# A change to a kernel

A Trainium2 kernel in raw Bass. Each change is traced through the code before it is run; then its result is given, and at the end why.

## The inputs

From the reference program:

~~~python
D_MODEL = 1024
BATCH = 1
SEQ = 1024
DEPTH = 2
DEC_BATCH = 8
DEC_SEQ = 1
PAST_LEN = 1024
PAGE_SIZE = 128
S5_WIDTH = D_MODEL // 2
S5_GROUP = 16
S5_GROUPS = S5_WIDTH // S5_GROUP
S5_STATE = 64
MLSTM_WIDTH = D_MODEL - S5_WIDTH
MLSTM_HEAD_DIM = 128
MLSTM_HEADS = MLSTM_WIDTH // MLSTM_HEAD_DIM
MLSTM_CHUNK = 64
ATT_HEAD_DIM = 128
ATT_HEADS = D_MODEL // ATT_HEAD_DIM
ATT_KV_HEADS = 2
ATT_GROUP = ATT_HEADS // ATT_KV_HEADS
ATT_WIDTH = ATT_HEADS * ATT_HEAD_DIM
IDX_HEADS = 8
IDX_DIM = 64
TOPK_MAX = 256
Q_BLOCK = 128
D_FF = 4 * D_MODEL
EPS = 1e-6
IN0_SIZES = (S5_WIDTH, MLSTM_WIDTH, MLSTM_WIDTH, MLSTM_WIDTH, MLSTM_WIDTH, MLSTM_HEADS, MLSTM_HEADS)
IN1_SIZES = (ATT_WIDTH, ATT_KV_HEADS * ATT_HEAD_DIM, ATT_KV_HEADS * ATT_HEAD_DIM, IDX_HEADS * IDX_DIM, IDX_DIM, IDX_HEADS)
IN0_WIDTH = sum(IN0_SIZES)
IN1_WIDTH = sum(IN1_SIZES)
kernel_name = "hybrid_s5_mlstm_dsa_decoder_step"
~~~

The reference program's inputs, by name, type and shape:

~~~text
x_prompt: float32 [1, 1024, 1024]
x_sample: float32 [8, 1, 1024]
state_s5_re: float32 [8, 32, 64]
state_s5_im: float32 [8, 32, 64]
state_mlstm_c: float32 [8, 4, 128, 128]
state_mlstm_n: float32 [8, 4, 128]
state_mlstm_m: float32 [8, 4]
cache_k: float32 [80, 128, 2, 128]
cache_v: float32 [80, 128, 2, 128]
cache_kidx: float32 [80, 128, 64]
page_table: int32 [8, 8]
norm_mix: float32 [2, 1024]
norm_mlp: float32 [2, 1024]
norm_final: float32 [1024]
w_in0: float32 [1024, 2568]
s5_lam_re: float32 [32, 64]
s5_lam_im: float32 [32, 64]
s5_log_dt: float32 [32]
s5_b_re: float32 [32, 64, 16]
s5_b_im: float32 [32, 64, 16]
s5_c_re: float32 [32, 16, 64]
s5_c_im: float32 [32, 16, 64]
s5_d: float32 [512]
w_glu: float32 [512, 512]
b_glu: float32 [512]
b_igate: float32 [4]
b_fgate: float32 [4]
w_out0: float32 [1024, 1024]
w_in1: float32 [1024, 2120]
w_out1: float32 [1024, 1024]
w_up: float32 [2, 1024, 4096]
w_down: float32 [2, 4096, 1024]
~~~

## The kernel

This version passes the check below. Parts that the changes do not touch are left out, as marked.

~~~python
import math
from contextlib import ExitStack
import concourse.bass as bass
import concourse.mybir as mybir
F32 = mybir.dt.float32
F32R = mybir.dt.float32r
I32 = mybir.dt.int32
ALU = mybir.AluOpType
ACT = mybir.ActivationFunctionType
AX_X = mybir.AxisListType.X
P = 128
D = 1024
KT = D // P
T = 1024
B = 8
N = T + B
CHUNKS = 3
CH = N // CHUNKS
# ... lines 19 to 25 left out
SC = 8
NC = T // SC
# ... lines 28 to 32 left out
DH = 128
# ... lines 34 to 48 left out
        self.sem = ctx.enter_context(nc.semaphore(name))
        self.base = 0
    def at(self, n):
        return n + self.base
    def passed(self, n):
        self.base += n
class Tiles:
    pass
class Machine:
    def __init__(self, ctx, nc, ins, outs):
# ... lines 59 to 65 left out
        self.inv_rms = sb("inv_rms", [P, N])
# ... lines 67 to 82 left out
        def signal(name):
            return Signal(ctx, nc, name)
        self.w_loaded0 = signal("w_loaded0")
        self.w_loaded1 = signal("w_loaded1")
        self.unit_done = signal("unit_done")
        self.set_free = signal("set_free")
# ... lines 89 to 101 left out
        self.x_back = signal("x_back")
        self.evac_a = signal("evac_a")
        self.evac_b = signal("evac_b")
        self.pe_a = signal("pe_a")
        self.pe_b = signal("pe_b")
        self.pe_c = signal("pe_c")
        self.pe_d = signal("pe_d")
        self.pe_e = signal("pe_e")
        self.act_a = signal("act_a")
        self.act_b = signal("act_b")
        self.act_c = signal("act_c")
        self.act_d = signal("act_d")
        self.act_e = signal("act_e")
        self.turned = signal("turned")
        self.applied = signal("applied")
        self.outer_done = signal("outer_done")
        self.key_alone = signal("key_alone")
        self.smp_keys = signal("smp_keys")
        self.smp_turned = signal("smp_turned")
        self.smp_rows = signal("smp_rows")
        self.smp_sum = signal("smp_sum")
        self.norms_in = signal("norms_in")
        self.state_out = signal("state_out")
        self.stage_in = [signal(f"stage_in{i}") for i in range(4)]
        self.dve_a = signal("dve_a")
        self.dve_b = signal("dve_b")
# ... lines 128 to 133 stand in the diff
        self.dma_a = signal("dma_a")
        self.dma_b = signal("dma_b")
        self.dma_c = signal("dma_c")
        self.dma_d = signal("dma_d")
        self.dma_e = signal("dma_e")
        self.dma_f = signal("dma_f")
        self.dma_g = signal("dma_g")
        self.dma_h = signal("dma_h")
        self.ring_out = [signal("ring_out0"), signal("ring_out1")]
        self.side_done = signal("side_done")
        self.side_free = [signal("side_free0"), signal("side_free1")]
        self.e_set = signal("e_set")
        self.u_clear = signal("u_clear")
        self.u_in = signal("u_in")
        self.k_out = signal("k_out")
        self.mt_in = signal("mt_in")
        self.scanned = signal("scanned")
        self.turned_back = signal("turned_back")
        self.s0_placed = signal("s0_placed")
        self.o_gated = signal("o_gated")
        self.y_out = signal("y_out")
        self.fin_set = signal("fin_set")
        self.page_in = [signal(f"page_in{b}") for b in range(B)]
    def tile(self, stack, name, shape, side="left"):
        return stack.enter_context(self.nc.sbuf_tensor(f"{name}{self.layer}", shape, F32, side=side))
def place_wide(m, name="proj", rows=20):
    m.proj = m.tile(m.right, name, [P, rows, N], side="right")
# ... lines 161 to 208 left out
def token_cols(n):
    return slice(n * CH, (n + 1) * CH)
def phase_load_x(m):
    nc = m.nc
    place_wide(m, "x_rows")
    x_tok = m.proj[:, 0:KT, 0:T]
    x_smp = m.proj[0:B, 8, 0:D]
    sq = m.proj[:, 9, 0:D]
    ssq = m.row_stat[:, 0]
    w_in = m.ins["w_in0"].rearrange("(k p) n -> p k n", p=P)
    with nc.Block() as block:
# ... lines 220 to 270 left out
        def _(dve):
            V = nc.vector
            V.memset(m.inv_rms[:, 0:1], 0.0).then_inc(m.set_free.sem, 2)
            V.memset(m.inv_rms[:, 1:2], 0.0).then_inc(m.unit_done.sem, 2)
            V.memset(m.inv_rms[:, 2:3], 0.0).then_inc(m.w_split.sem, 2)
# ... lines 276 to 285 left out
    m.unit_done.passed(2)
# ... lines 287 to 303 left out
def split_unit(pool, m, slot, j):
    w_loaded = m.w_loaded1 if slot else m.w_loaded0
    pool.wait_ge(w_loaded.sem, w_loaded.at(16 * j + 16))
    pool.wait_ge(m.unit_done.sem, m.unit_done.at(2 * j + slot - 1))
# ... lines 308 to 315 left out
        last = m.nc.gpsimd.tensor_tensor(parts(lo[:, k]), x[:, k], hi[:, k], ALU.subtract)
    return last
def product_parts(nc, out, w_hi, w_lo, x_hi, x_lo, first, last):
    for n, (w, x) in enumerate(((w_hi, x_hi), (w_hi, x_lo), (w_lo, x_hi))):
        for c in range(CHUNKS):
            ins = nc.tensor.matmul(out[c], parts(w), parts(x[:, token_cols(c)]), start=first and n == 0,
                                   stop=last and n == 2)
    return ins
def unit_matmuls(pe, m, slot, j, x_hi, x_lo, ready=None):
    banks = [m.ps[3 * slot + c][:, 0:CH] for c in range(CHUNKS)]
    pe.wait_ge(m.w_split.sem, m.w_split.at(2 * j + slot + 1))
    pe.wait_ge(m.set_free.sem, m.set_free.at(2 * j + slot + 1))
    for k in range(KT):
        if ready:
            ready(k)
        last = product_parts(m.nc, banks, m.w_hi[:, slot, k, :], m.w_lo[:, slot, k, :], x_hi[:, k], x_lo[:, k],
                             k == 0, k == KT - 1)
    last.then_inc(m.unit_done.sem, 1)
def units_passed(m, n):
    m.w_loaded0.passed(16 * (n // 2))
    m.w_loaded1.passed(16 * (n // 2))
    for s in (m.unit_done, m.set_free, m.w_split):
# ... lines 338 to 340 left out
def low_tile(dve, m, x_hi, x_lo, gain, k, before=0):
# ... lines 342 to 344 left out
def square_tile(act, m, k, before=0):
    if k >= 3:
        act.wait_ge(m.sq_used.sem, m.sq_used.at(before * (KT - 1) + k - 2))
    m.nc.scalar.activation(m.sq[k % 2] if k else m.inv_rms[:], m.resid[:, k, :], ACT.Square).then_inc(m.sq_done.sem, 1)
def add_square(dve, m, k, before=0):
    dve.wait_ge(m.sq_done.sem, m.sq_done.at(before * KT + k + 1))
    if k:
        dve.drain()
        m.nc.vector.tensor_tensor(m.inv_rms[:], m.inv_rms[:], m.sq[k % 2], ALU.add).then_inc(m.sq_used.sem, 1)
# ... lines 354 to 358 left out
def last_tile_act(act, m, gain):
# ... lines 360 to 362 left out
    m.nc.scalar.activation(m.inv_rms[:], m.inv_rms[:], ACT.Sqrt).then_inc(m.inv_done.sem, 1)
def last_tile_dve(dve, m, gain):
    low_tile(dve, m, m.x_hi, m.x_lo, gain, KT - 1)
    add_square(dve, m, KT - 1)
    for c in range(CHUNKS):
        dve.wait_ge(m.ssq_done.sem, m.ssq_done.at(c + 1))
        ins = m.nc.vector.tensor_scalar(m.inv_rms[:, token_cols(c)], m.ps[6 + c % 2][:, 0:CH], 1.0 / D, EPS, ALU.mult, ALU.add)
# ... lines 370 to 372 left out
    m.nc.vector.reciprocal(m.inv_rms[:], m.inv_rms[:]).then_inc(m.mean_set.sem, 1)
    dve.wait_ge(m.inv_done.sem, m.inv_done.at(1))
def first_units(pe, m):
    nc = m.nc
    tile_ready = norm_ready(pe, m)
    def ready(k):
        if k == KT - 2:
            pe.wait_ge(m.sq_used.sem, m.sq_used.at(KT - 1))
            for c in range(CHUNKS):
                if c == 2:
                    pe.wait_ge(m.mean_part.sem, m.mean_part.at(1))
                nc.tensor.matmul(m.ps[6 + c % 2][:, 0:CH], m.ones[:], m.inv_rms[:, token_cols(c)], start=True, stop=True
# ... lines 385 to 395 left out
def tile_final(eng, m, u):
    eng.wait_ge(m.set_free.sem, m.set_free.at(u + 3))
# ... lines 398 to 400 left out
        self.at = 0
# ... lines 402 to 418 left out
    at = a.at
# ... lines 420 to 456 left out
def side_schedule():
    at = {}
# ... lines 459 to 466 left out
    for b, slot in enumerate(((11, 6), (12, 1), (12, 6), (13, 3), (15, 5), (16, 0), (16, 4), (17, 1))):
        put(*slot, "swap_in", b)
    for b, slot in enumerate(((12, 3), (13, 0), (13, 5), (14, 0), (16, 2), (16, 7), (17, 4), (17, 7))):
        put(*slot, "swap_out", b)
    for i, slot in enumerate(((14, 4), (14, 6), (15, 0), (15, 1), (15, 2), (17, 2), (17, 5), (17, 6), (18, 1), (18, 4),
# ... lines 472 to 479 left out
    return at, order, {task: n for n, task in enumerate(order)}
def phase_in0(m):
# ... lines 482 to 499 left out
    def bank(*task):
# ... lines 501 to 513 left out
    with nc.Block() as block:
# ... lines 515 to 540 left out
        def _(sp):
            def load(u):
                load_unit(sp, m, u % 2, u // 2, w_in[:, :, u * P:u * P + P])
            def store(u):
                if u < 16:
                    sp.wait_ge(m.set_free.sem, m.set_free.at(u + 3))
                else:
                    sp.wait_ge(m.o_gated.sem, m.o_gated.at(u - 15))
                dst = m.s5_dram[u * P:(u + 1) * P] if u < 4 else m.ml_dram[:, u - 4]
                sp.dma_start(dst, m.ring[u % 2][:]).then_inc(m.ring_out[u % 2].sem, 16)
# ... lines 551 to 554 left out
            for part, name in enumerate(("re", "im")):
# ... lines 556 to 558 left out
            for at, name in enumerate(("re", "im", "re")):
                sp.dma_start(s.s0_rows[:, :, GS * at:GS * at + GS],
                             m.ins["state_s5_" + name].rearrange("(a b) g s -> (b g) a s", a=2)).then_inc(m.dma_c.sem, 16)
            for part, name in enumerate(("re", "im")):
# ... lines 563 to 567 left out
            with nc.allow_non_contiguous_dma("16 bytes a row"):
# ... lines 569 to 578 left out
            for slot in range(2):
                sp.wait_ge(m.ring_out[slot].sem, m.ring_out[slot].at(16 * units // 2))
        @block.tensor
        def _(pe):
# ... lines 583 to 588 left out
            def lam():
                begin("lam", 0)
                pe.wait_ge(m.dma_a.sem, m.dma_a.at(80))
                for part in range(2):
                    last = nc.tensor.transpose(bank("lam", 0)[:, G * part:G * part + G], s.lam_rows[:, part, :],
                                               m.ident[0:G, 0:G])
                last.then_inc(m.side_done.sem, 1)
            def s0():
                begin("s0", 0)
                pe.wait_ge(m.dma_c.sem, m.dma_c.at(48))
                for turned in range(2):
                    for a in range(2):
                        last = nc.tensor.transpose(bank("s0", 0)[:, P * (2 * turned + a):P * (2 * turned + a) + P],
                                                   s.s0_rows[:, a, GS * turned:GS * turned + P], m.ident[:])
                last.then_inc(m.side_done.sem, 1)
            def c(part):
                begin("c", part)
                pe.wait_ge(m.dma_b.sem, m.dma_b.at(64))
                for t in range(4):
                    last = nc.tensor.transpose(bank("c", part)[:, P * t:P * t + P], s.c_rows[:, part, t, :], m.ident[:])
                last.then_inc(m.side_done.sem, 1)
            def et(i):
                begin("et", i)
                pe.wait_ge(m.e_set.sem, m.e_set.at(i + 1))
                for n in range(QUAD):
                    last = nc.tensor.transpose(bank("et", i)[:, P * n:P * n + P], s.e[:, QUAD * i + n], m.ident[:])
                last.then_inc(m.side_done.sem, 1)
            def k(half):
                begin("k", half)
                pe.wait_ge(m.e_set.sem, m.e_set.at(G // QUAD))
                for n in range(G // 2):
                    g = half * (G // 2) + n
                    last = nc.tensor.matmul(bank("k", half)[:, GC * n:GC * n + GC], s.e[:, g], s.ct0[:, g], start=True, stop=True)
                last.then_inc(m.side_done.sem, 1)
            def m1(i):
# ... lines 624 to 627 left out
                for n, g in enumerate(range(*tri[i])):
                    last = nc.tensor.matmul(bank("m1", i)[:, UW * n:UW * n + UW], s.et[:, g], s.u[:, g], start=True, stop=True)
                last.then_inc(m.side_done.sem, 1)
            def swap_in(b):
                begin("swap_in", b)
                both_freed(pe, "m1", (QUAD * b + QUAD - 1) // 3)
                nc.tensor.matmul(bank("swap_in", b).rearrange("p (g n) -> p g n", g=QUAD), s.swap, s.bp[:, quad(b), 1:1 + NC],
                                 start=True, stop=True).then_inc(m.side_done.sem, 1)
            def swap_out(b):
                begin("swap_out", b)
                pe.wait_ge(m.scanned.sem, m.scanned.at(b + 1))
                nc.tensor.matmul(bank("swap_out", b).rearrange("p (g n) -> p g n", g=QUAD), s.swap, s.bp[:, quad(b), 1:1 + NC],
                                 start=True, stop=True).then_inc(m.side_done.sem, 1)
            def y(i):
# ... lines 642 to 646 left out
                for n, g in enumerate(range(*tri[i])):
                    out = bank("y", i)[:, YW * n:YW * n + YW]
# ... lines 649 to 651 left out
            def final(_):
                begin("fin", 0)
                pe.wait_ge(m.turned_back.sem, m.turned_back.at(G // QUAD))
                out = bank("fin", 0)
# ... lines 656 to 673 left out
            for u in range(2, units):
                def beside(step, u=u):
                    for kind, i in side_at.get((u, step), ()):
# ... lines 677 to 679 left out
            pe.wait_ge(m.set_free.sem, m.set_free.at(units + 1))
            for step in range(KT):
                last = product_parts(nc, [m.ps[chunk][0:36, 0:CH] for chunk in range(CHUNKS)], m.last_hi[:, step],
                                     m.last_lo[:, step], m.x_hi[:, step], m.x_lo[:, step], step == 0, step == KT - 1)
            last.then_inc(m.pe_a.sem, 1)
        @block.scalar
        def _(act):
# ... lines 687 to 698 left out
            def load_u():
                act.wait_ge(m.ring_out[0].sem, m.ring_out[0].at(32))
                act.wait_ge(m.ring_out[1].sem, m.ring_out[1].at(32))
                act.wait_ge(m.u_clear.sem, m.u_clear.at(1))
                for step in range(SC):
                    rows = slice(P - GC * step - GC, P - GC * step)
                    act.dma_start(s.u[rows, :, 0:NC], by_channel[:, :, NC * step:NC * step + NC]).then_inc(m.u_in.sem, 16)
                act.dma_start(s.u[P - GC:P, :, NC + 1:YW], by_channel[:, :, T:N]).then_inc(m.u_in.sem, 16)
                act.dma_start(s.u[0:GC, :, YW:UW], by_channel[:, :, T:N]).then_inc(m.u_in.sem, 16)
            def et(i):
                done(act, "et", i)
                nc.scalar.copy(s.et[:, quad(i)].rearrange("p g n -> p (g n)"), bank("et", i)).then_inc(free("et", i), 1)
            def k(half):
                done(act, "k", half)
                nc.scalar.copy(s.kall[:, half * (G // 2):(half + 1) * (G // 2)].rearrange("p g c -> p (g c)"),
                               bank("k", half)[:, 0:G // 2 * GC]).then_inc(free("k", half), 1)
# ... lines 715 to 721 left out
            def m1(i):
                done(act, "m1", i)
                g0, g1 = tri[i]
                nc.scalar.copy(s.bp[:, g0:g1, 1:BW], bank("m1", i)[:, 0:UW * (g1 - g0)].rearrange("p (g n) -> p g n", n=UW)
# ... lines 726 to 730 left out
            def y(i):
                done(act, "y", i)
                g0, g1 = tri[i]
                nc.scalar.copy(s.u[:, g0:g1, 0:YW], bank("y", i)[:, 0:YW * (g1 - g0)].rearrange("p (g n) -> p g n", n=YW)
                               ).then_inc(free("y", i), 1)
                for half in range(2):
                    g = slice(half * (G // 2), (half + 1) * (G // 2))
                    if g0 < g.stop <= g1:
                        both_freed(act, "y", i)
                        for step in range(SC):
                            act.dma_start(y_channel[:, g, NC * step:NC * step + NC], s.u[GC * step:GC * step + GC, g, 0:NC]
                                          ).then_inc(m.y_out.sem, 16)
                        act.dma_start(y_channel[:, g, T:N], s.u[0:GC, g, NC + 1:YW]).then_inc(m.y_out.sem, 16)
            def final(_):
                done(act, "fin", 0)
                out = bank("fin", 0)
                nc.scalar.copy(fin[0:G, 0:P], out[0:G, 0:P])
                nc.scalar.copy(fin[:, P:3 * P], out[:, P:3 * P]).then_inc(m.fin_set.sem, 1)
                act.wait_ge(m.fin_set.sem, m.fin_set.at(1))
                for part, name in enumerate(("re", "im")):
# ... lines 751 to 755 left out
            def gate(u):
                act.wait_ge(m.set_free.sem, m.set_free.at(u + 3))
# ... lines 758 to 760 left out
            for u in range(2, units):
                for step in range(KT):
                    for kind, i in side_at.get((u, step), ()):
# ... lines 764 to 770 left out
        def _(dve):
# ... lines 772 to 782 left out
            V.tensor_copy(m.inv_rms[:, 0:512], m.ps[6][:])
            V.tensor_copy(m.inv_rms[:, 512:T], m.ps[7][:]).then_inc(m.evac_a.sem, 1)
            dve.wait_ge(m.mean_part.sem, m.mean_part.at(2))
            V.tensor_copy(m.inv_rms[:, T:N], m.ps[6][:, 0:B]).then_inc(m.evac_a.sem, 1)
            V.drain()
            def evac(u):
                dve.wait_ge(m.unit_done.sem, m.unit_done.at(u + 1))
                if u >= 2:
                    dve.wait_ge(m.ring_out[u % 2].sem, m.ring_out[u % 2].at(16 * (u // 2)))
                out = m.ring[u % 2]
                for c in range(CHUNKS):
                    src, r, dst = m.ps[3 * (u % 2) + c][:, 0:CH], m.inv_rms[:, token_cols(c)], out[:, token_cols(c)]
                    if u < 4:
                        w = CH // SC if c < 2 else NC - 2 * (CH // SC)
                        c0 = c * (CH // SC)
                        if c == 2:
                            V.tensor_tensor(out[:, T:N], src[:, SC * w:CH], r[:, SC * w:CH], ALU.mult)
                        dst = out[:, 0:T].rearrange("p (s c) -> p c s", s=SC)[:, c0:c0 + w, :]
                        src, r = (t[:, 0:SC * w].rearrange("p (c s) -> p c s", s=SC) for t in (src, r))
                    last = V.tensor_tensor(dst, src, r, ALU.mult)
                last.then_inc(m.set_free.sem, 1)
# ... lines 804 to 815 left out
            def angles():
                done(dve, "lam", 0)
                V.tensor_copy(s.lam, bank("lam", 0)[:, 0:2 * G].rearrange("p (a g) -> p a g", a=2)).then_inc(free("lam", 0), 1)
# ... lines 819 to 897 left out
            def samples():
                done(dve, "s0", 0)
                rows = bank("s0", 0).rearrange("p (t b g) -> p t b g", t=2, b=B)
# ... lines 901 to 942 left out
            def c_first():
                done(dve, "c", 0)
                done(dve, "c", 1)
                rows = [bank("c", part).rearrange("p (g c) -> p g c", g=G) for part in range(2)]
# ... lines 947 to 952 left out
            def c_quad(i):
                rows = [bank("c", part).rearrange("p (g c) -> p g c", g=G)[:, quad(i)] for part in range(2)]
# ... lines 955 to 992 left out
            def rotate(b):
# ... lines 994 to 996 left out
                V.tensor_tensor(t, bank("swap_in", b).rearrange("p (g n) -> p g n", g=QUAD), table_quad(1, b), ALU.mult
# ... lines 998 to 1004 left out
                for g in range(QUAD * b, QUAD * b + QUAD):
                    row = s.bp[:, g, 1:1 + NC]
                    last = V.tensor_tensor_scan(row, s.size[:, g:g + 1].to_broadcast([P, NC]), row, 0.0, ALU.mult, ALU.add)
                last.then_inc(m.scanned.sem, 1)
            def rotate_back(b):
# ... lines 1010 to 1012 left out
                V.tensor_tensor(t, bank("swap_out", b).rearrange("p (g n) -> p g n", g=QUAD), table_quad(1, b), ALU.mult
# ... lines 1014 to 1076 left out
            for c in range(CHUNKS):
                for rows in (slice(0, 4), slice(32, 36)):
                    V.tensor_tensor(m.gates[rows, 0, token_cols(c)], m.ps[c][rows, 0:CH], m.inv_rms[rows, token_cols(c)], ALU.mult)
# ... lines 1080 to 1097 left out
    for slot, q in enumerate(m.side_free):
        q.passed(len([n for n in range(len(side_order) - 1) if n % 2 == slot]))
    for q in m.ring_out:
# ... lines 1101 to 1149 left out
def phase_ml_front(m):
# ... lines 1151 to 1162 left out
    with nc.Block() as block:
        @block.sync
        def _(sp):
# ... lines 1166 to 1172 left out
            with nc.allow_non_contiguous_dma("32 bytes a row"):
# ... lines 1174 to 1189 left out
        def _(act):
# ... lines 1191 to 1197 left out
            def tanh(k):
                act.wait_ge(m.dve_b.sem, m.dve_b.at(k + 1))
                nc.scalar.activation(inner[:, k], inner[:, k], ACT.Tanh, scale=cubic * math.sqrt(2 / math.pi)
# ... lines 1201 to 1204 left out
            nc.scalar.activation(s.tmp, s.tmp, ACT.Exp, scale=-1.0).then_inc(m.act_c.sem, 1)
# ... lines 1206 to 1213 left out
            def gate(o):
                act.wait_ge(m.pe_a.sem, m.pe_a.at(o + 1))
                for c in range(CHUNKS):
                    last = nc.scalar.activation(gated[:, o, token_cols(c)], m.ps[3 * (o % 2) + c][:, 0:CH], ACT.Sigmoid,
                                                bias=m.b_glu[:, o:o + 1], scale=0.5)
# ... lines 1219 to 1222 left out
            nc.scalar.copy(s.pack[0:4], s.ig[:, 0:T])
            nc.scalar.activation(s.pack[64:68], s.mask[:, 0:T], ACT.Exp)
            nc.scalar.activation(s.pack[96:100], s.mx[:, 0:T], ACT.Exp, scale=-1.0)
# ... lines 1226 to 1305 left out
        def _(pe):
            def rows(o, k):
                for c in range(CHUNKS):
                    last = nc.tensor.matmul(m.ps[3 * (o % 2) + c][:, 0:CH], w_glu[:, k, o * P:(o + 1) * P],
                                            y[:, k, token_cols(c)], start=(k == 0), stop=(k == 3))
# ... lines 1311 to 1343 left out
def phase_ml_chunks(m):
    nc = m.nc
    s = m.ml
    scale = DH ** -0.5
    ps_a, ps_s, ps_v, ps_k = m.ps[0], m.ps[1], m.ps[2], m.ps[3]
    W = DH + 1
    heads = lambda bank: bank[:].rearrange("p (h t) -> p h t", h=MH)
# ... lines 1351 to 1359 left out
    with nc.Block() as block:
# ... lines 1361 to 1482 left out
        def _(act):
            for c in range(NMC):
# ... lines 1485 to 1495 left out
                nc.scalar.copy(s.v_ext[c % 2][:, :, 0:DH], heads(ps_v)).then_inc(m.act_b.sem, 1)
# ... lines 1497 to 1499 left out
                if c == 0:
                    act.wait_ge(m.smp_turned.sem, m.smp_turned.at(2))
                    nc.scalar.copy(s.n_rows[0:B * MH, 1], v_bank[0:B * MH, 0:P]).then_inc(m.act_e.sem, 1)
            act.wait_ge(m.mean_part.sem, m.mean_part.at(1))
            nc.scalar.copy(s.n_rows[0:MH, 0], ps_a[0:MH, 0:P]).then_inc(m.act_e.sem, 1)
# ... lines 1505 to 1528 left out
        def _(dve):
            V = nc.vector
            def weigh(c):
                dve.wait_ge(m.pe_b.sem, m.pe_b.at(c + 1))
                dve.wait_ge(m.pool_a.sem, m.pool_a.at(c + 1))
                V.scalar_tensor_tensor(s.probs[c % 2], heads(ps_s), scale, s.probs[c % 2], ALU.mult, ALU.mult
# ... lines 1535 to 1592 left out
            V.scalar_tensor_tensor(s.kw, k, scale, s.bc_s[:, 1], ALU.mult, ALU.mult).then_inc(m.smp_keys.sem, 1)
# ... lines 1594 to 1629 left out
def phase_out(m, w_name, layer):
# ... lines 1631 to 1636 left out
    with nc.Block() as block:
# ... lines 1638 to 1657 left out
        def _(act):
            for k in range(KT):
                nc.scalar.copy(parts(x_hi[:, k]), m.normed[:, k]).then_inc(m.tiles_ready.sem, 1)
# ... lines 1661 to 1684 left out
def add_unit(dve, m, slot, u, tile):
    nc = m.nc
    dve.wait_ge(m.unit_done.sem, m.unit_done.at(u + 1))
    for c in range(CHUNKS):
        x = m.resid[:, bass.ds(tile, 1), token_cols(c)].rearrange("p a n -> p (a n)")
        last = nc.vector.tensor_tensor(x, m.ps[3 * slot + c][:, 0:CH], x, ALU.add)
    last.then_inc(m.set_free.sem, 1)
def phase_mlp(m, layer):
# ... lines 1693 to 1701 left out
    with nc.Block() as block:
# ... lines 1703 to 1753 left out
        def _(act):
            last_tile_act(act, m, m.g_mlp[layer])
            with act.Fori(0, FF_GROUPS * KT // 2) as i:
                for slot in range(2):
# ... lines 1758 to 1762 left out
                    nc.scalar.copy(parts(x), m.relu[slot]).then_inc(m.act_a.sem, 1)
# ... lines 1764 to 1771 left out
        def _(dve):
# ... lines 1773 to 1778 left out
            def rectify(g, j, slot, first=False):
                u = j * 2 + slot
                dve.wait_ge(m.unit_done.sem, m.unit_done.at(g * per_group + u + 1))
                if not first:
                    dve.wait_ge(m.dve_b.sem, m.dve_b.at(g * KT + u - 1))
                for c in range(CHUNKS):
                    last = nc.vector.scalar_tensor_tensor(m.relu[slot][:, token_cols(c)], m.ps[3 * slot + c][:, 0:CH], 0.0,
                                                          m.inv_rms[:, token_cols(c)], ALU.max, ALU.mult)
                last.then_inc(m.dve_a.sem, 1)
                dve.wait_ge(m.dve_a.sem, m.dve_a.at(g * KT + u + 1))
                nc.vector.memset(m.mark[:], 0.0).then_inc(m.set_free.sem, 1)
# ... lines 1790 to 1819 left out
def phase_final(m):
# ... lines 1821 to 1824 left out
    m.sq = [m.inv_rms[:], m.tile(m.left, "y_sq", [P, N])[:]]
# ... lines 1826 to 1832 left out
    with nc.Block() as block:
# ... lines 1834 to 1844 left out
        def _(pe):
# ... lines 1846 to 1858 left out
            for t in range(n_out):
                last = nc.tensor.matmul(m.ps[6][0:rows(t), t:t + 1], m.inv_rms[:, t * P:t * P + rows(t)], m.ones[:, 0:1],
# ... lines 1861 to 1899 left out
Q_UNITS, KV_UNITS, QI_UNITS = 8, 4, 4
def score_width(i):
    return P * (i + 1)
def l1_tiles(m):
# ... lines 1904 to 1908 left out
    at = 2 * N + KT * (IDIM + IH)
# ... lines 1910 to 1922 left out
    s.q_s = x.take(B, AH)
# ... lines 1924 to 1927 left out
    s.after = x.take(TB)
# ... lines 1929 to 1936 left out
    s.before = x.take(B, PAGES, parts=SB)
# ... lines 1938 to 1954 left out
def phase_in1(m):
# ... lines 1956 to 1962 left out
    with nc.Block() as block:
# ... lines 1964 to 1981 left out
        def _(pe):
# ... lines 1983 to 1986 left out
            pe.wait_ge(m.set_free.sem, m.set_free.at(units + 1))
            for k in range(KT):
                last = product_parts(nc, [m.ps[c][0:M, 0:CH] for c in range(CHUNKS)], m.last_hi[:, k], m.last_lo[:, k],
# ... lines 1990 to 2001 left out
        def _(dve):
            last_tile_dve(dve, m, m.g_mix[1])
            for u in range(units):
                dve.wait_ge(m.unit_done.sem, m.unit_done.at(u + 1))
                for c in range(CHUNKS):
                    last = nc.vector.tensor_tensor(m.proj[:, QIT + u, token_cols(c)], m.ps[3 * (u % 2) + c][:, 0:CH],
                                                   m.inv_rms[:, token_cols(c)], ALU.mult)
                last.then_inc(m.set_free.sem, 1)
            dve.wait_ge(m.pe_a.sem, m.pe_a.at(1))
            for c in range(CHUNKS):
                nc.vector.tensor_tensor(m.proj[0:M, KI, token_cols(c)], m.ps[c][0:M, 0:CH],
                                        m.inv_rms[0:M, token_cols(c)], ALU.mult)
# ... lines 2014 to 2020 left out
def phase_rows(m):
# ... lines 2022 to 2024 left out
    x = m.proj
# ... lines 2026 to 2082 left out
def phase_index(m):
    nc = m.nc
    s = m.l1
    x = m.proj
# ... lines 2087 to 2093 left out
    with nc.Block() as block:
# ... lines 2095 to 2149 left out
        def _(act):
            for n, (i, h) in enumerate(steps):
# ... lines 2152 to 2160 left out
        def _(dve):
# ... lines 2162 to 2197 left out
            for n, (i, h) in enumerate(steps):
# ... lines 2199 to 2232 left out
def phase_topk(m):
# ... lines 2234 to 2258 left out
    s.q_rows = q_rows
    w_in = m.ins["w_in1"].rearrange("(k p) n -> p k n", p=P)
    w_out = m.ins["w_out1"].rearrange("(k p) n -> p k n", p=P)
    units = Q_UNITS + KV_UNITS
    limits = news[:, 256:256 + TB]
    base = news[:, 272:272 + TB].bitcast(I32)
    next_bit = news[:, 288:320].bitcast(I32)
    n_blocks = TB + 1
    n_pages = m.ins["cache_k"].shape[0]
    BITS = 31
    def unit_steps(step):
        if step < 0:
            return range(0, 6)
        if step < first_turn - 1:
            return range(3 * step + 6, min(3 * step + 9, KT * Q_UNITS))
        return range(KT * Q_UNITS + 2 * (step - first_turn + 1), KT * Q_UNITS + 2 * (step - first_turn + 2))
    def unit_banks(u):
        at = 3 * (u % 2) if u < Q_UNITS else 0
        return [m.ps[at + c][:, 0:CH] for c in range(CHUNKS)]
    ended = {}
    for step in range(-1, BITS):
        for n in unit_steps(step):
            if n % KT == KT - 1:
                ended[step + 1] = n // KT
    with nc.Block() as block:
        @block.sync
        def _(sp):
# ... lines 2286 to 2292 stand in the diff
                    page = sp.value_load(s.table[0:1, b * PAGES + j:b * PAGES + j + 1], min_val=0, max_val=n_pages - 1)
                    if j == 0 and b >= 2:
                        sp.wait_ge(m.pe_b.sem, m.pe_b.at(KVH * (b - 1)))
                    sp.dma_start(k_pages[b % 2][:, j], m.ins["cache_k"][bass.ds(page, 1)].rearrange("a p h d -> p (a h d)")
                                 ).then_inc(m.page_in[b].sem, 16)
            load(2)
            load(3)
            load_keys(0)
            load_keys(1)
            for u in range(Q_UNITS):
                store(u)
                load(u + 4)
            for b in range(2, B):
                load_keys(b)
            for slot in range(2):
                load_unit(sp, m, slot, units // 2, w_out[:, :, slot * P:slot * P + P])
            for slot in range(2):
                sp.wait_ge(m.ring_out[slot].sem, m.ring_out[slot].at(16 * Q_UNITS // 2))
            sp.wait_ge(m.unit_done.sem, m.unit_done.at(units))
            for back, cols in ((m.dma_a, slice(0, T // 2)), (m.dma_b, slice(T // 2, T))):
                sp.dma_start(q_rows[:, :, cols], m.q_dram[:, :, cols]).then_inc(back.sem, 16)
            sp.wait_ge(m.act_c.sem, m.act_c.at(n_blocks))
            for name, rows, new in (("k", k_rows, smp[:, 0:KVH * DH]), ("v", s.v_tok, smp[:, KVH * DH:])):
                sp.dma_start(m.outs["p_" + name].rearrange("b (t p) h d -> p (b t) (h d)", p=P), rows).then_inc(m.stored.sem, 16)
# ... lines 2317 to 2324 stand in the diff
                u, k = n // KT, n % KT
                if k == 0:
                    pe.wait_ge(m.w_split.sem, m.w_split.at(u + 1))
                    pe.wait_ge(m.set_free.sem, m.set_free.at(u + 1 if u <= Q_UNITS else u + 2))
                last = product_parts(nc, unit_banks(u), m.w_hi[:, u % 2, k, :], m.w_lo[:, u % 2, k, :], x_hi[:, k], x_lo[:, k],
                                     k == 0, k == KT - 1)
                if k == KT - 1:
                    last.then_inc(m.unit_done.sem, 1)
            def turn_keys(t):
                b, g = tasks[t]
                if t == 0:
                    pe.wait_ge(m.set_free.sem, m.set_free.at(Q_UNITS + 2))
                if g == 0:
                    pe.wait_ge(m.page_in[b].sem, m.page_in[b].at(16 * PAGES))
                if t == two_from + 1:
                    pe.wait_ge(m.set_free.sem, m.set_free.at(units + 2))
                if t >= 1:
                    pe.wait_ge(m.act_b.sem, m.act_b.at(t if t <= two_from else t - 1))
                for j in range(PAGES):
                    last = nc.tensor.transpose(turned_of(t)[j // 4][:, (j % 4) * PAGE:(j % 4 + 1) * PAGE],
                                               k_pages[b % 2][:, j, g * DH:(g + 1) * DH], m.ident[:])
                last.then_inc(m.pe_b.sem, 1)
            def key_logits(t):
                b, g = tasks[t]
                pe.wait_ge(m.act_b.sem, m.act_b.at(t + 1))
                for j in range(PAGES):
                    at = (j * B + b) * AH + g * AG
                    last = nc.tensor.matmul(s_bank[:, at:at + AG], keys_t[t % 2][:, j], s.q_s[:, b, g * AG:(g + 1) * AG],
                                            start=True, stop=True)
                last.then_inc(m.pe_c.sem, 1)
            def rows(t):
                n = P if t < TB else B
                cols = slice(t * P, t * P + n)
                if t == 0:
                    pe.wait_ge(m.set_free.sem, m.set_free.at(units + 2))
                    pe.wait_ge(m.act_b.sem, m.act_b.at(2 * B))
                if t >= 2:
                    pe.wait_ge(m.act_c.sem, m.act_c.at(t - 1))
                for i, tile in enumerate((KT1, KT1 + 1, VT1, VT1 + 1)):
                    last = nc.tensor.transpose(m.ps[2 * (t % 2) + i // 2][0:n, (i % 2) * P:(i % 2 + 1) * P], m.proj[:, tile, cols],
                                               m.ident[:])
                last.then_inc(m.pe_d.sem, 1)
            group = s.same.rearrange("p b j -> p (b j)")
            for step in range(-1, BITS):
                pe.wait_ge(m.dve_b.sem, m.dve_b.at(step + 2))
                nc.tensor.matmul(counts[0:SB, 0:1], group, s.cnt[0:SB, 0:1], start=True, stop=True).then_inc(m.pe_a.sem, 1)
                t = step - first_turn
                if t >= 1:
                    key_logits(t - 1)
                if t >= 0:
                    turn_keys(t)
                for n in unit_steps(step):
                    unit_step(n)
            t = BITS - first_turn
            n = unit_steps(BITS - 1).stop
# ... lines 2380 to 2387 left out
            pe.wait_ge(m.dve_b.sem, m.dve_b.at(BITS + 2))
            nc.tensor.matmul(counts[0:SB, 0:1], group, s.cnt[0:SB, 0:1], start=True, stop=True)
            nc.tensor.matmul(counts[0:SB, 1:2], s.before.rearrange("p b j -> p (b j)"), s.cnt[0:SB, 1:2],
                             start=True, stop=True).then_inc(m.pe_a.sem, 1)
            for k in range(2, KT):
                unit_step(KT * (units - 1) + k)
            pe.wait_ge(m.dve_e.sem, m.dve_e.at(1))
            nc.tensor.transpose(news[:, SB:2 * SB], s.page_score[:, 0:PAGE], m.ident[0:SB, 0:SB])
            nc.tensor.matmul(news[:, 2 * SB:2 * SB + B], m.ones[0:SB, :], s.last_val, start=True, stop=True)
            t += 1
            next_keys()
            while t < 2 * B - 1:
                t += 1
                turn_keys(t)
                key_logits(t - 1)
            key_logits(2 * B - 1)
            pe.wait_ge(m.dve_d.sem, m.dve_d.at(1))
            nc.tensor.matmul(news[:, 0:SB], m.ones[:], s.new_logit.rearrange("p b h -> p (b h)"), start=True, stop=True
                             ).then_inc(m.pe_e.sem, 1)
            for t in range(n_blocks):
                rows(t)
        @block.scalar
        def _(act):
            def copy_keys(t):
                act.wait_ge(m.pe_b.sem, m.pe_b.at(t + 1))
                if t >= 2:
                    act.wait_ge(m.pe_c.sem, m.pe_c.at(t - 1))
# ... lines 2415 to 2420 stand in the diff
                    if n in by_act:
# ... lines 2422 to 2427 stand in the diff
                copy_keys(t)
            for t in range(n_blocks):
                n = P if t < TB else B
                act.wait_ge(m.pe_d.sem, m.pe_d.at(t + 1))
                for i, dst in enumerate((k_rows[:, t], s.v_tok[:, t]) if t < TB else (smp[:, 0:KVH * DH], smp[:, KVH * DH:])):
                    last = nc.scalar.copy(dst, m.ps[2 * (t % 2) + i][0:n, 0:KVH * DH])
                last.then_inc(m.act_c.sem, 1)
        @block.vector
        def _(dve):
            V = nc.vector
            V.memset(s.cnt, 0.0)
            V.memset(s.cand, 0.0)
            V.memset(s.need, 0.0)
            V.memset(s.keep, 0)
            for k in range(BITS - 1):
                V.memset(next_bit[:, k:k + 1], (3 << k) >> 1)
            V.memset(s.limit, 0.0)
            V.drain()
            V.memset(s.cnt[:, 1:2], 1e9)
            width = lambda i, x: x.shape[1] if i else PAGES * x.shape[1]
            for i, x, n in sets:
                V.memset(s.limit[:, i:i + 1], width(i, x) - TOPK + 0.5)
# ... lines 2450 to 2461 stand in the diff
            def count(i, mark, x, n):
                V.tensor_scalar(mark[0:n], x, s.cand[0:n, i:i + 1], 0.0, ALU.is_lt, ALU.add, accum_out=s.cnt[0:n, i:i + 1])
                if i == 0:
                    V.drain().then_inc(m.dve_b.sem, 1)
            for mark, (i, x, n) in zip(marks, sets):
                count(i, mark, x, n)
            V.drain()
            dve.wait_ge(m.pe_a.sem, m.pe_a.at(1))
            V.tensor_copy(s.cnt[0:SB, 0:1], counts[0:SB, 0:1])
            V.drain()
            V.tensor_tensor(s.need, s.cnt, s.limit, ALU.is_gt)
            V.tensor_scalar(s.after, s.limit, -1.0, TOPK - 0.5, ALU.mult, ALU.add)
            V.drain()
            V.tensor_scalar(s.sign, s.need, -2.0, 1.0, ALU.mult, ALU.add)
            V.tensor_tensor(s.after, s.after, s.need, ALU.mult)
            V.drain()
            V.tensor_tensor(s.limit, s.limit, s.after, ALU.add)
            for i, x, n in sets:
                V.tensor_scalar(x, x, s.sign[0:n, i:i + 1], None, ALU.mult)
            V.drain()
            V.tensor_copy(s.after, s.limit)
            V.memset(s.cand.bitcast(I32), 1 << (BITS - 1))
            V.memset(base, 1 << (BITS - 2))
            V.drain()
            for i, x, n in sets:
                if i in by_act:
                    V.tensor_scalar(s.after[:, i:i + 1], s.limit[:, i:i + 1], 2.0, -0.5 - width(i, x), ALU.mult, ALU.add)
            V.drain()
            V.tensor_copy(limits, s.after)
            V.drain().then_inc(m.dve_a.sem, 1)
            for step in range(BITS):
                k = BITS - 1 - step
                for mark, (i, x, n) in zip(marks, sets):
                    if i not in by_act:
# ... lines 2496 to 2502 stand in the diff
                V.tensor_tensor(s.keep[:, 1:TB], s.cnt[:, 1:TB], limits[:, 1:TB], ALU.is_le)
                dve.wait_ge(m.pe_a.sem, m.pe_a.at(step + 2))
                V.tensor_tensor(s.keep[0:SB, 0:1], counts[0:SB, 0:1], s.after[0:SB, 0:1], ALU.is_le)
                V.drain()
                ins = V.scalar_tensor_tensor(s.cand.bitcast(I32), s.keep, k, base, ALU.logical_shift_left, ALU.bitwise_or)
                if step < BITS - 1:
                    ins.then_inc(m.dve_a.sem, 1)
                V.drain()
            V.scalar_tensor_tensor(s.after, s.cand, 0.75 * 2.0 ** -23, s.cand, ALU.mult, ALU.add)
            V.memset(s.cnt, 0.0)
            V.drain()
            for mark, (i, x, n) in zip(marks, sets):
                if i in by_act:
                    V.tensor_scalar(mark, x, s.after[:, i:i + 1], 0.0, ALU.is_lt, ALU.add, accum_out=s.cnt[:, i:i + 1])
            V.tensor_copy(s.tau, s.cand)
            V.drain()
            V.tensor_tensor(s.need, s.cnt, s.limit, ALU.is_le)
            V.tensor_tensor(s.after, s.after, s.cand, ALU.subtract)
            V.drain()
            V.tensor_tensor(s.after, s.after, s.need, ALU.mult)
            for i, x, n in sets:
                V.tensor_scalar(x, x, s.sign[0:n, i:i + 1], None, ALU.mult)
            V.drain()
            for i in by_act:
                V.tensor_tensor(s.tau[:, i:i + 1], s.cand[:, i:i + 1], s.after[:, i:i + 1], ALU.add)
            V.drain()
            V.tensor_tensor(s.tau, s.tau, s.sign, ALU.mult)
            for u in range(max(ended.values()) + 1, units - 1):
                evict(u)
            V.drain()
            for i, x, n in sets:
                w = x.shape[1]
                if i == 4:
                    evict(units - 1)
                    V.drain()
                    for g in range(KVH):
                        ins = V.tensor_tensor(s.new_logit[:, :, g * AG:(g + 1) * AG], s.q_s[:, :, g * AG:(g + 1) * AG],
                                              m.proj[:, KT1 + g, T:N].unsqueeze(2).to_broadcast([P, B, AG]), ALU.mult)
                    ins.then_inc(m.dve_d.sem, 1)
                tau, cnt, need = s.tau[0:n, i:i + 1], s.cnt[0:n, i:i + 1], s.need[0:n, i:i + 1]
                V.tensor_scalar(junk[0:n, 0:w], x, tau, 0.0, ALU.is_gt, ALU.add, accum_out=cnt)
                if i:
                    V.tensor_scalar(equal[0:n, 0:w], x, tau, None, ALU.is_equal)
                    V.drain()
                    V.tensor_scalar(need, cnt, -1.0, float(TOPK), ALU.mult, ALU.add)
                else:
                    V.tensor_scalar(equal[0:n, 0:w], x, tau, 0.0, ALU.is_equal, ALU.add, accum_out=s.cnt[0:n, 1:2])
                    V.drain().then_inc(m.dve_b.sem, 1)
                    dve.wait_ge(m.pe_a.sem, m.pe_a.at(BITS + 2))
                    V.tensor_scalar(need, counts[0:SB, 0:1], -1.0, float(TOPK), ALU.mult, ALU.add)
                    V.drain()
                    V.tensor_tensor(need, need, counts[0:SB, 1:2], ALU.subtract)
                V.tensor_tensor_scan(rank[0:n, 0:w], equal[0:n, 0:w], equal[0:n, 0:w], 0.0, ALU.add, ALU.max)
                V.drain()
                V.scalar_tensor_tensor(rank[0:n, 0:w], rank[0:n, 0:w], need, equal[0:n, 0:w], ALU.is_le, ALU.mult)
                V.drain()
                V.tensor_tensor(rank[0:n, 0:w], rank[0:n, 0:w], junk[0:n, 0:w], ALU.add)
                V.drain()
                V.tensor_scalar(x, rank[0:n, 0:w], -NEG, NEG, ALU.mult, ALU.add)
                V.drain()
                if i == 0:
                    V.tensor_scalar(s.last_val, s.last_row, x[:, PAGE:PAGE + 1], None, ALU.mult).then_inc(m.dve_e.sem, 1)
            dve.wait_ge(m.pe_e.sem, m.pe_e.at(1))
            V.tensor_copy(s.mask_t.rearrange("p b j -> p (b j)"), news[:, SB:2 * SB])
            V.tensor_copy(s.mask_new, news[:, 2 * SB:2 * SB + B])
            V.tensor_copy(s.new_logit.rearrange("p b h -> p (b h)"), news[:, 0:SB])
            dve.wait_ge(m.pe_c.sem, m.pe_c.at(2 * B))
            V.drain()
            V.tensor_tensor(s.s_logit, s_bank[:].rearrange("p (j b h) -> p j b h", j=PAGES, b=B),
                            s.mask_t.rearrange("p b j -> p j b").unsqueeze(3).to_broadcast([P, PAGES, B, AH]), ALU.add)
            V.tensor_tensor(s.new_logit, s.new_logit, s.mask_new.unsqueeze(2).to_broadcast([P, B, AH]), ALU.add)
    for q in (m.dve_a, m.act_a):
        q.passed(BITS)
    for q in (m.dve_b, m.pe_a):
        q.passed(BITS + 2)
    for q in (m.pe_b, m.pe_c, m.act_b):
        q.passed(2 * B)
    for q in (m.dve_d, m.dve_e, m.pe_e):
        q.passed(1)
    for q in (m.pe_d, m.act_c):
        q.passed(n_blocks)
    for q in m.page_in:
# ... lines 2585 to 2590 stand in the diff
    s = m.l1
    scale = DH ** -0.5
    r = Carver(m.resid[:])
    masked = [r.take(T) for _ in range(2)]
    probs_t = [r.take(TB, P) for _ in range(2)]
    o_tok = [r.take(DH) for _ in range(2)]
    ps_s = [m.ps_pair[0], m.ps_pair[1]]
    by_dve, by_act = m.ps[4], m.ps[5]
    ps_o, ps_ot = m.ps[6], m.ps[7]
    st = s.stat
    x = m.proj
    heads = [(i, h) for i in range(TB) for h in range(AH)]
    n_heads = len(heads)
    quarters = lambda rows: [m.proj[:, row, p * KVH * DH:(p + 1) * KVH * DH] for row in rows for p in range(PAGES // 2)]
    spare = r.take(PAGES, KVH * DH)
    old_keys = Carver(m.keys[:, :, TB * KVH * DH:]).take(PAGES, KVH * DH)
    v_pages = [quarters((0, 1)), quarters((VT1, VT1 + 1)), [spare[:, j] for j in range(PAGES)],
               [old_keys[:, j] for j in range(PAGES)]]
    BH = B * AH
    flat3 = lambda t: t.rearrange("p b h -> p (b h)")
    flat4 = s.s_logit.rearrange("p j b h -> p (j b h)")
    by_j = s.s_logit.rearrange("p j b h -> p j (b h)")
    last_page = m.ins["cache_v"].shape[0] - 1
    top_row, top_all, sum_all, o_smp = ps_o[0:BH, DH:DH + P], ps_o[:, 256:256 + BH], ps_o[:, 320:320 + BH], ps_o[:, 384:384 + BH]
    top_at, spread_at, exp_at, add_at, sum_at, out_at = 0, 2, 5, 7, 8, 60
    smp_at = {12 + 3 * t: (t // KVH, t % KVH) for t in range(B * KVH)}
    def dve_blocks(i):
        return (i + 1) // 2
    with nc.Block() as block:
# ... lines 2620 to 2710 left out
        def _(dve):
            V = nc.vector
            def mask(n):
# ... lines 2714 to 2722 left out
                V.tensor_scalar(st[:, a + 1:a + 2], st[:, a:a + 1], -scale, None, ALU.mult).then_inc(m.dve_a.sem, 1)
# ... lines 2724 to 2786 left out
        def _(act):
            def exps(n):
# ... lines 2789 to 2792 left out
                nc.scalar.activation(masked[n % 2][:, 0:w], masked[n % 2][:, 0:w], ACT.Exp, bias=st[:, a + 1:a + 2],
                                     scale=scale, accum_out=st[:, a + 2:a + 3]).then_inc(m.act_a.sem, 1)
            def copy_t(n):
# ... lines 2796 to 2800 left out
                nc.scalar.copy(probs_t[n % 2][:, half:i + 1].rearrange("p a n -> p (a n)"), by_act[:, 0:(i + 1 - half) * P]
                               ).then_inc(m.act_b.sem, 1)
            def out(n):
                i, h = heads[n]
                act.wait_ge(m.pe_d.sem, m.pe_d.at(n + 1))
                nc.scalar.copy(m.normed[:, h, i * P:(i + 1) * P], ps_ot[:, 0:P]).then_inc(m.act_c.sem, 1)
            exps(0)
            exps(1)
            for n in range(n_heads + 2):
# ... lines 2810 to 2815 left out
                if n == exp_at:
                    act.wait_ge(m.dve_d.sem, m.dve_d.at(3))
                    nc.scalar.activation(flat4, flat4, ACT.Exp, scale=scale)
                    nc.scalar.activation(flat3(s.new_p), flat3(s.new_p), ACT.Exp, scale=scale).then_inc(m.act_d.sem, 1)
# ... lines 2820 to 2833 left out
def program(nc, ins, outs):
    with ExitStack() as ctx:
        m = Machine(ctx, nc, ins, outs)
        m.spill = nc.dram_tensor("resid_spill", [P, KT, N], F32).ap()
        m.s5_dram = nc.dram_tensor("s5_by_channel", [S5_W, N], F32).ap()
        m.y_dram = nc.dram_tensor("s5_outputs", [S5_W, N], F32).ap()
        m.ml_dram = nc.dram_tensor("ml_inputs", [P, 16, N], F32).ap()
# ... lines 2841 to 2871 left out
~~~

## The check

Each version is built for the chip and then run in the instruction-level simulator with its race detector on. The run must end, and the outputs must be finite and agree with the reference within bounds. A version can fail by a data race, a semaphore race, a deadlock, NaN or inf, wrong values, a read of memory that it has not written, or a refusal by the build. The simulator fills memory that was never written with NaN and refuses most reads of bytes that still belong to an earlier tile.

## Change 1, to the kernel above

~~~diff
--- before.py
+++ after.py
@@ -128,6 +128,7 @@
         self.dve_c = signal("dve_c")
         self.dve_d = signal("dve_d")
         self.dve_e = signal("dve_e")
+        self.q_scaled = signal("q_scaled")
         self.pool_a = signal("pool_a")
         self.pool_b = signal("pool_b")
         self.pool_c = signal("pool_c")
@@ -2286,7 +2287,7 @@
             def load(u):
                 load_unit(sp, m, u % 2, u // 2, w_in[:, :, u * P:u * P + P])
             def store(u):
-                sp.wait_ge(m.set_free.sem, m.set_free.at(u + 3))
+                sp.wait_ge(m.q_scaled.sem, m.q_scaled.at(u + 1))
                 sp.dma_start(m.q_dram[:, u], m.proj[:, u % 2]).then_inc(m.ring_out[u % 2].sem, 16)
             def load_keys(b):
                 for j in range(PAGES):
@@ -2317,8 +2318,16 @@
                 sp.dma_start(m.outs["s_" + name].rearrange("b a h d -> (b a) (h d)"), new).then_inc(m.stored.sem, 16)
         @block.gpsimd
         def _(pool):
+            def scale(u):
+                pool.wait_ge(m.set_free.sem, m.set_free.at(u + 3))
+                row = m.proj[:, u % 2]
+                nc.gpsimd.tensor_tensor(row, row, m.inv_rms[:], ALU.mult)
+                nc.gpsimd.drain()
+                nc.gpsimd.tensor_copy(s.q_s[:, :, u], row[:, T:N]).then_inc(m.q_scaled.sem, 1)
             for u in range(2, units):
                 split_unit(pool, m, u % 2, u // 2)
+                if u - 2 < Q_UNITS:
+                    scale(u - 2)
         @block.tensor
         def _(pe):
             def unit_step(n):
@@ -2415,6 +2424,13 @@
                 for half in range(2):
                     last = nc.scalar.copy(keys_t[t % 2][:, 4 * half:4 * half + 4].rearrange("p j k -> p (j k)"), turned_of(t)[half][:])
                 last.then_inc(m.act_b.sem, 1)
+            def copy_unit(u):
+                act.wait_ge(m.unit_done.sem, m.unit_done.at(u + 1))
+                if u >= 2:
+                    act.wait_ge(m.ring_out[u % 2].sem, m.ring_out[u % 2].at(16 * (u // 2)))
+                for c, bank in enumerate(unit_banks(u)):
+                    last = nc.scalar.copy(m.proj[:, u % 2, token_cols(c)], bank)
+                last.then_inc(m.set_free.sem, 1)
             for step in range(BITS):
                 act.wait_ge(m.dve_a.sem, m.dve_a.at(step + 1))
                 for mark, (n, x, rows) in zip(marks, sets):
@@ -2422,6 +2438,8 @@
                         last = nc.scalar.activation(mark, x, ACT.Sign, bias=s.cand[:, n:n + 1], scale=-1.0,
                                                     accum_out=s.cnt[:, n:n + 1])
                 last.then_inc(m.act_a.sem, 1)
+                if ended.get(step, Q_UNITS) < Q_UNITS:
+                    copy_unit(ended[step])
                 if step >= first_turn:
                     copy_keys(step - first_turn)
             for t in range(BITS - first_turn, 2 * B):
@@ -2450,12 +2468,9 @@
             V.drain()
             def evict(u):
                 dve.wait_ge(m.unit_done.sem, m.unit_done.at(u + 1))
+                dve.wait_ge(m.set_free.sem, m.set_free.at(u + 2))
                 banks = unit_banks(u)
-                if u < Q_UNITS:
-                    V.tensor_tensor(s.q_s[:, :, u], banks[2][:, CH - B:CH], m.inv_rms[:, T:N], ALU.mult)
-                    if u >= 2:
-                        dve.wait_ge(m.ring_out[u % 2].sem, m.ring_out[u % 2].at(16 * (u // 2)))
-                dst = m.proj[:, u % 2 if u < Q_UNITS else u - Q_UNITS + 2]
+                dst = m.proj[:, u - Q_UNITS + 2]
                 for c in range(CHUNKS):
                     last = V.tensor_tensor(dst[:, token_cols(c)], banks[c], m.inv_rms[:, token_cols(c)], ALU.mult)
                 last.then_inc(m.set_free.sem, 1)
@@ -2496,7 +2511,7 @@
                         count(i, mark, x, n)
                 if step >= 1:
                     V.tensor_tensor(base, s.cand.bitcast(I32), next_bit[:, k:k + 1].to_broadcast([P, TB]), ALU.bitwise_xor)
-                if step in ended:
+                if ended.get(step, 0) >= Q_UNITS:
                     evict(ended[step])
                 V.drain()
                 dve.wait_ge(m.act_a.sem, m.act_a.at(step + 1))
@@ -2585,6 +2600,7 @@
         q.passed(16 * PAGES)
     for q in m.ring_out:
         q.passed(16 * Q_UNITS // 2)
+    m.q_scaled.passed(Q_UNITS)
     units_passed(m, units)
 def phase_attend(m):
     nc = m.nc
~~~

### Trace

1. The hunks in order.
 - Machine: a new semaphore `q_scaled`.
 - `store(u)` on sync: the wait moves from `set_free.at(u + 3)` to `q_scaled.at(u + 1)`. The DMA still reads `m.proj[:, u % 2]`.
 - Pool: new `scale(u)`, which multiplies `proj` row `u % 2` by `inv_rms` in place, drains, then copies `row[:, T:N]` to `s.q_s[:, :, u]` with `q_scaled` +1. It runs after `split_unit` of unit u+2.
 - Scalar: new `copy_unit(u)`, three PSUM banks to `proj` row `u % 2`, `set_free` +1, called after the Sign work of a step.
 - Vector `evict`: only units 8 and up; a new wait `set_free.at(u + 2)`; the `q_s` write and the ring wait leave.
 - Vector step loop: evicts only when `ended.get(step, 0) >= Q_UNITS`.
 - End of phase: `q_scaled.passed(Q_UNITS)`.

2. Schedule of units. `units = 12`. `unit_steps(-1)` is 0..5 and step s gives 3s+6..3s+8, capped at 64. Index 63 is reached only at step 19, so `ended[20] = 7`. The capped branch must cover step 19, so `first_turn - 1 >= 20`. From step `first_turn - 1` on, each step gives two indices from 64. Write F for `first_turn`. Unit 8 (64..71) runs in steps F-1..F+2, unit 9 (72..79) starts at step F+3, unit 10 (80) at F+7.

3. `set_free` has two incrementing engines now. Can a wait be met by the wrong one? It starts the phase at 2 over its base. Scalar adds units 0..7, giving 10. Vector's first is `evict(8)`, behind `set_free.at(10)`, and `evict(9)` waits for 11. The two sets of increments are strictly ordered. With F at least 21, unit 7 is copied at Scalar step 20, before `turn_keys(0)` waits for 10 at step F. Every unit has one owner: units 0..7 Scalar, 8 and 9 Vector in the loop, 10 and 11 Vector later. This closes.

4. PSUM banks. `copy_unit(u)` waits `unit_done.at(u + 1)`. PE restarts unit 2 on banks 0..2 only at `set_free.at(3)`, which is unit 0 copied; unit 7 at `set_free.at(8)`, unit 5 copied; unit 8 at 9, unit 6 copied. The increment is on the last of three copies, and Scalar is a strict FIFO as the Trainium skill's TensorE page states. The Scalar source is fp32 PSUM and the destination fp32 SBUF, both legal. Closed.

5. The `proj` row ring. `copy_unit(2)` waits `ring_out[0].at(16)`, so `store(0)` has landed. `store(0)` waits `q_scaled.at(1)`, set by the last Pool instruction of `scale(0)`. Thus Pool's in-place product, its read for `q_s` and the DMA read all precede the overwrite. Trip u=7 needs `ring_out[1]` at 48, that is `store(5)`. Within Pool, the copy reads the same partitions of the row after a drain. Closed.

6. Deadlock. Does Pool, Scalar and sync form a cycle? Pool runs split(2), scale(0), split(3), scale(1), split(4), and so on to split(9), scale(7), split(10), split(11). `scale(0)` needs Scalar's copy of unit 0, whose own wait is only for unit 0, behind the `dve_a` wait and the Sign work of its step. Sync issues load(2), load(3), keys 0 and 1, store(0), load(4), store(1), load(5). `store(1)` needs scale(1), which needs split(3), whose load went out first. In general `store(u)` needs load(u+2), issued after `store(u-2)`. Middle trip: `copy_unit(4)` needs `store(2)`, hence scale(2), hence split(4), whose load followed `store(0)`. No edge goes back. The inside of `load_unit` is left out, but its calls and order are unchanged.

7. Operands of Pool. The row and `inv_rms` are both [128, 1032] in SBUF, and `q_s[:, :, u]` and `row[:, T:N]` are both [128, 8]. No PSUM is touched by Pool. `inv_rms` is finished in `phase_in1` and only read in the printed lines here.

8. Readers of `q_s`. The old writer was Vector, before its `set_free` increment for the same unit. So `pe.wait_ge(m.set_free.sem, m.set_free.at(Q_UNITS + 2))` in `turn_keys(0)` also covered all eight columns. Now that value says only that Scalar has copied the banks. The write of column 7 comes after it: `scale(7)` itself waits `set_free.at(10)`. Which other wait takes PE past the Pool write?

9. `key_logits(t)` waits `act_b.at(t + 1)` and then reads `s.q_s[:, b, g * AG:(g + 1) * AG]`. The definition of `tasks` is left out, but `load_keys(b)` waits `pe_b.at(KVH * (b - 1))` and `turn_keys` waits for pages at `g == 0`, which fit b-major order; task 1 is then b=0, g=1, reading heads 4..7. It is called at step F+2. `act_b` comes from `copy_keys`, which waits only `pe_b` and `pe_c` in its printed lines.

10. Indirect paths to `scale(6)` and `scale(7)`:
 - `w_split`: at unit 8 PE waits for 9, meaning split(8), which stands after scale(5) on Pool. Unit 9 waits for split(9), after scale(6), but starts at step F+3. Unit 10 waits for split(10), the first behind scale(7), at step F+7. All of `key_logits(1)` is at F+2.
 - `ring_out`: Scalar's last ring wait is for `store(5)`, covering scale(5) only.
 - `page_in`: pages 0 and 1 are requested before the stores. Page set 2 is requested after `store(7)`, so its wait does cover scale(7), but it is in `turn_keys(4)` at step F+4.
 - `dve_b`: Vector waits on `act_a`, `pe_a`, `unit_done` and `set_free`, none raised by `scale`.
 - `q_scaled`: its only waiter is sync.
 Columns 6 and 7 therefore have no ordering edge to `key_logits(1)`. With g=1 at t=1, both are read. This distance does not depend on F.

11. Correction to the scope of step 10: task 0 reads heads 0..3, written by scale(0..3), and the unit 8 wait covers them. Task 2 reads heads 0..3 again and is covered. Task 3 reads heads 4..7 at step F+4. `key_logits(3)` is issued before `turn_keys(4)` in that step, so only the unit 9 wait precedes it; column 7 is still uncovered. Later odd tasks follow the page set 2 wait.

12. Vector's later read of `q_s` for `new_logit` follows `evict(11)`, whose `unit_done.at(12)` needs split(11), behind scale(7). It is ordered. `q_scaled` receives 8 increments and is passed by 8.

13. Weighing. Rings, banks, counts and progress close. The fault is PE's read of `q_s` columns 6 and 7 in `key_logits(1)`, beside Pool's unsignalled writes. Pool may in practice be finished some steps earlier, so values could still come out right, but a race detector judges by ordering and no semaphore gives it. If Pool were late, the read would meet unwritten bytes, a less likely first symptom. The forecast is a data race on `s.q_s`.

Verdict before the run: it fails with a data race (chance of passing: 8 in 100).

### Result

The version failed with a data race.

~~~text
RaceCondition: Single-core race (core 0)
READ(small1) without proper synchronization with prior op WRITE(small1) which is Pool instruction #935, but this READ is only synchronized with Pool instructions through #933.
Prior Instruction I-10481 :  PL TensorCopy out=[dt.float32@small1_set+782:[[2140, 128], [8, 8]]] in=[dt.float32@proj1_set+1024:[[6192, 128], [1, 8]]]  update:S[q_scaled]++1
Current Instruction I-11248 :  PE Matmult wait:S[act_b]>=15 out=[dt.float32@ps2_set+516:[[1024, 128], [1, 4]]] in=[dt.float32@small1_set+780:[[2140, 128], [1, 4]], dt.float32@keys1_set+5120:[[6144, 128], [1, 128]]] start_tensor_calc=True stop_tensor_calc=True tile_size=(128, 128) tile_position=(0, 0) 
~~~

## Trying a fix

Step 10 found this fault. The write at `small1` 782, eight steps of 8, is column 6 from `scale(6)`; the PE read of 780 to 783, behind `act_b` 15, is heads 4..7 in `key_logits(1)`. A repair can make PE wait for all eight `q_scaled` increments; `key_logits(0)` covers every task.

~~~diff
--- before.py
+++ after.py
@@ -2356,4 +2356,6 @@
             def key_logits(t):
                 b, g = tasks[t]
+                if t == 0:
+                    pe.wait_ge(m.q_scaled.sem, m.q_scaled.at(Q_UNITS))
                 pe.wait_ge(m.act_b.sem, m.act_b.at(t + 1))
                 for j in range(PAGES):
~~~

The eighth increment stands on the copy of `scale(7)`, so every column is written before PE first reads `q_s`. The new risk is a deadlock: `scale(7)` needs unit 7 copied and `split_unit` of unit 9, which waits for unit 7 on PE; both precede `key_logits(0)`. The load of unit 9 follows `store(5)`, which needs nothing later from PE. Left-out waits in `load_unit` and a hidden second race remain the doubt. Chance of passing: 88 in 100.

The patched version passed the check.

The run confirms that the added wait closes the race with no deadlock; the patched version was not run on a chip. The patch cures it. In the forecast, "both precede `key_logits(0)`" is too wide: unit 7 does, but the split of unit 9 had no edge to that read. By the inferred task order task 0 reads only heads 0..3, which step 11 found covered, so the same wait at `t == 1` should be enough and would leave task 0 unordered with `scale(6)` and `scale(7)` (not run).

## Why change 1 failed

The deciding rule is in the code and the message: a read on another engine needs a semaphore path from its writer. Before the change Vector wrote each column ahead of its `set_free` increment, so the wait in `turn_keys(0)` protected `key_logits`. The overview page of the Trainium skill calls unsynchronised concurrent access a real hazard. A chip could use stale query columns if Pool ran late (not run).

The trace in hindsight. Steps 8 to 10 decided it, and they hold. The b-major order of `tasks` in step 9 was inferred from waits, with the definition left out; the message agrees with it. Step 2 only bounded `first_turn`, whose definition is also left out, and step 3's eviction of unit 9 inside the loop rests on that. The exposure of column 7 in steps 10 and 11 is not named by the message; the patched version's wait for eight increments removes it. Step 13 calls Pool's writes unsignalled, which is wrong: each one raises `q_scaled`, and what is missing is a wait for it on PE.

To carry over. When a buffer's write moves to another engine under a new semaphore, list every reader of that buffer and check that each one's wait reaches the new writer, since an old count such as `set_free` may still be met while no longer meaning that the bytes are written.
